# A change to a kernel

A Trainium2 kernel in raw Bass. Each change is traced through the code before it is run; then its result is given, and at the end why.

## The inputs

From the reference program:

~~~python
D_MODEL = 1024
BATCH = 1
SEQ = 512
DEPTH = 1
GRID_W = 64
CTX_LEN = 256
D_MIX = D_MODEL
D_REC = D_MIX // 2
D_ATT = D_MIX - D_REC
HEAD_DIM = 64
N_ATT_HEADS = D_ATT // HEAD_DIM
N_REC_BLOCKS = 8
REC_BLOCK = D_REC // N_REC_BLOCKS
CONV_W = 4
CONV_PAD_LEFT = 2
LRU_C = 8.0
WIN_ROWS = 8
WIN_COLS = 16
D_FF = 2816
N_MOD = 9
RES_W_FFN = 0.5
EPS = 1e-6
NEG_INF = -1e30
C_RG = D_REC
C_Q = 2 * D_REC
C_K = C_Q + D_ATT
C_V = C_K + D_ATT
D_IN = C_V + D_ATT
kernel_name = "hybrid_rglru_natten_macaron_dit_layer"
_drawn_inputs = setup_inputs
def setup_inputs(seed: int = 0) -> dict:
    key = jax.random.key(seed)
    ks = jax.random.split(key, 24)
    nrm = jax.random.normal
    f32 = jnp.float32
    lam_u = jax.random.uniform(ks[20], (DEPTH, 2, D_REC), f32, 0.9, 0.999)
    a0 = lam_u ** (1.0 / LRU_C)
    return {
        "x": nrm(ks[0], (BATCH, SEQ, D_MODEL), f32),
        "c": nrm(ks[1], (BATCH, D_MODEL), f32),
        "ctx": nrm(ks[2], (BATCH, CTX_LEN, D_MODEL), f32),
        "c_ctx": nrm(ks[3], (D_MODEL,), f32),
        "w_mod": nrm(ks[4], (DEPTH, D_MODEL, N_MOD * D_MODEL), f32) * D_MODEL ** -0.5,
        "b_mod": nrm(ks[5], (DEPTH, N_MOD * D_MODEL), f32) * 0.02,
        "norm_pre": 1.0 + 0.05 * nrm(ks[6], (DEPTH, 3, D_MODEL), f32),
        "norm_post": 1.0 + 0.05 * nrm(ks[7], (DEPTH, 3, D_MODEL), f32),
        "ffn1_w_gu": nrm(ks[8], (DEPTH, D_MODEL, 2 * D_FF), f32) * D_MODEL ** -0.5,
        "ffn1_w_down": nrm(ks[9], (DEPTH, D_FF, D_MODEL), f32) * D_FF ** -0.5,
        "ffn2_w_gu": nrm(ks[10], (DEPTH, D_MODEL, 2 * D_FF), f32) * D_MODEL ** -0.5,
        "ffn2_w_down": nrm(ks[11], (DEPTH, D_FF, D_MODEL), f32) * D_FF ** -0.5,
        "w_in": nrm(ks[12], (DEPTH, D_MODEL, D_IN), f32) * D_MODEL ** -0.5,
        "w_out": nrm(ks[13], (DEPTH, D_MIX, D_MODEL), f32) * D_MIX ** -0.5,
        "conv_w": nrm(ks[14], (DEPTH, CONV_W, D_REC), f32) * CONV_W ** -0.5,
        "conv_b": nrm(ks[15], (DEPTH, D_REC), f32) * 0.02,
        "lru_wa": nrm(ks[16], (DEPTH, 2, N_REC_BLOCKS, REC_BLOCK, REC_BLOCK), f32) * REC_BLOCK ** -0.5,
        "lru_ba": nrm(ks[17], (DEPTH, 2, D_REC), f32) * 0.02,
        "lru_wx": nrm(ks[18], (DEPTH, 2, N_REC_BLOCKS, REC_BLOCK, REC_BLOCK), f32) * REC_BLOCK ** -0.5,
        "lru_bx": nrm(ks[19], (DEPTH, 2, D_REC), f32) * 0.02,
        "lru_lambda": jnp.log(a0) - jnp.log1p(-a0),
        "na_rpb": nrm(ks[21], (DEPTH, N_ATT_HEADS, 2 * WIN_ROWS - 1, 2 * WIN_COLS - 1), f32) * 0.1,
    }
def setup_inputs(seed=0):
    import zlib
    import numpy as np
    out = dict(_drawn_inputs(seed))
    spreads = {}
    factors = {'conv_b': 3.67, 'lru_ba': 49.223, 'lru_bx': 8.0, 'na_rpb': 50.909}
    for name, (base, spread) in spreads.items():
        noise = np.random.default_rng([zlib.crc32(name.encode()), seed]).standard_normal(out[name].shape)
        drawn = base * np.exp(spread * noise) if base else spread * noise
        out[name] = __import__('jax').numpy.asarray(drawn.astype(out[name].dtype))
    for name, factor in factors.items():
        out[name] = (out[name] * factor).astype(out[name].dtype)
    return out
~~~

## The kernel

This version passes the check below. Parts that the changes do not touch are left out, as marked.

~~~python
from contextlib import ExitStack
import concourse.bass as bass
from concourse import mybir
F32 = mybir.dt.float32
F32R = mybir.dt.float32r
ALU = mybir.AluOpType
ACT = mybir.ActivationFunctionType
AX_X = mybir.AxisListType.X
P = 128
D = 1024
KC = D // P
HALF_D = D // 2
LAT, CTX = 512, 256
TOK = LAT + CTX
NLT, NCT = LAT // P, CTX // P
NTT = NLT + NCT
# ... lines 17 to 19 left out
REC = 512
RC = REC // P
GRID_W, ROWS = 64, 8
NH, DH = 8, 64
HPAIRS = NH // 2
QCOLS = 16
KCOLS = 32
NBLK = GRID_W // QCOLS
KSTART = [0, 8, 24, 32]
LOCK = ROWS * KCOLS
UNITS = 2 * NBLK
# ... lines 31 to 34 left out
SLOTS = 6
PADW = 776
# ... lines 37 to 46 left out
N_ALT, N_IN, N_OUT = 16, 20, 8
T_GATE = 2 * N_ALT
T_OUT = T_GATE + (N_IN - N_ALT)
N_MIX = T_OUT + N_OUT
# ... lines 51 to 64 left out
RAW = U_FFN1
def mix_use(n):
    return MIX[n % SLOTS], U_MIX[MIX[n % SLOTS]] + n // SLOTS
def step_tile(n):
    return 2 * n if n < N_ALT else T_GATE + n - N_ALT
def known(v):
    return isinstance(v, int)
def build(nc, x, c, ctx_in, c_ctx, w_mod, b_mod, norm_pre, norm_post, w_gu1, w_dn1, w_gu2, w_dn2,
# ... lines 73 to 81 left out
    rpb_full = nc.dram_tensor("rpb_full", (3, P, NH, LOCK), F32, kind="Internal").ap()
    with ExitStack() as ctx:
        base = 16512
        ctx.enter_context(nc.sbuf_tensor("fence", [P, (229344 - base) // 4], F32))
        def at(name, off, shape, dt=F32):
            return nc.alloc_sbuf_tensor_at(name, shape, dt, offset=base + off)
        YX_O = 0
        HH_O = YX_O + 4 * NTT * D
        HL_O = HH_O + 4 * KC * TOK
        W_O = HL_O + 4 * KC * TOK
        M_O = W_O + 3 * SLOTS * 4 * D
        S_O = M_O + 62656
        YX = at("YX", YX_O, [P, NTT, D])
        HH = at("HH", HH_O, [P, KC, TOK], F32R)
        HL = at("HL", HL_O, [P, KC, TOK], F32R)
        WR = at("WR", W_O, [P, SLOTS, D])
        WH = at("WH", W_O + SLOTS * 4 * D, [P, SLOTS, D], F32R)
        WL = at("WL", W_O + 2 * SLOTS * 4 * D, [P, SLOTS, D], F32R)
# ... lines 100 to 120 left out
        XR = at("XR", M_O, [P, RC, PADW])
        T = at("T", M_O + 12416, [P, 3, SCANW])
        Q = at("Q", M_O + 21696, [P, HPAIRS, LAT])
        K = at("K", M_O + 29888, [P, HPAIRS, TOK])
        V = at("V", M_O + 42176, [P, HPAIRS, TOK])
        GR = at("GR", M_O + 54464, [P, RC, LAT])
        XC = at("XC", M_O + 54464, [P, SCANW])
        T3 = at("T3", M_O + 54464 + 3104, [P, SCANW])
# ... lines 129 to 136 stand in the diff
        YR6 = at("YR6", M_O + 42176, [P, 6, LAT], F32R)
        YR7 = [at(f"YR7_{j}", HL_O + 4 * TOK * (6 + j), [P, LAT], F32R) for j in range(2)]
        YRH = [YR6[:, j, :] for j in range(4)]
        YRL = [YR6[:, 4, :], YR6[:, 5, :], YR7[0][:, :], YR7[1][:, :]]
        YAH = at("YAH", M_O, [P, HPAIRS, LAT], F32R)
        YAL = at("YAL", M_O + 54464, [P, HPAIRS, LAT], F32R)
# ... lines 143 to 155 stand in the diff
        def small(name, shape, dt=F32):
            t = at(name, so[0], shape, dt)
            n = 4
            for v in shape[1:]:
# ... lines 160 to 163 left out
        IDENT = small("IDENT", [P, P])
        MOD = small("MOD", [P, 72, 2])
# ... lines 166 to 169 left out
        APRE = small("APRE", [P, KC, 2])
# ... lines 171 to 177 left out
        NMX = small("NMX", [P, UNITS])
        DEN = small("DEN", [P, UNITS])
        RDEN = small("RDEN", [P, UNITS])
        PS = ctx.enter_context(nc.psum_tensor("PS", [P, 8, 512], F32))
        def sem(name):
            return ctx.enter_context(nc.semaphore(name))
        landed, hi_made, lo_made, used = ([sem(f"{n}{i}") for i in range(SLOTS)]
# ... lines 185 to 188 left out
        c_in, rows_in, rpb_zeroed, rpb_put, rpb_spread, bias_in, gw_in, stored = (sem(n) for n in (
            "c_in", "rows_in", "rpb_zeroed", "rpb_put", "rpb_spread", "bias_in", "gw_in", "stored"))
        zero_set, ident_set, mhalf_set, y_zeroed, gw_zeroed, pads_zeroed, ones_set = (sem(n) for n in (
            "zero_set", "ident_set", "mhalf_set", "y_zeroed", "gw_zeroed", "pads_zeroed", "ones_set"))
        c_turned, rows_turned, c1_made, c2_made, cs_made, c4_hi, c4_made, lam_abs, lam_exp, logc_made = (sem(n) for n in (
            "c_turned", "rows_turned", "c1_made", "c2_made", "cs_made", "c4_hi", "c4_made", "lam_abs", "lam_exp", "logc_made"))
        mrow_act, mrow_dve, mod01_turned, mod01_made, a_made, mod_own, mod_hi, mod_lo, mod_red, mod_made, mod78_made = (
            sem(n) for n in ("mrow_act", "mrow_dve", "mod01_turned", "mod01_made", "a_made", "mod_own", "mod_hi",
                             "mod_lo", "mod_red", "mod_made", "mod78_made"))
        sq_pre, sq_post, rstd_pre, rstd_post, pool_own, dve_own = (sem(n) for n in (
            "sq_pre", "sq_post", "rstd_pre", "rstd_post", "pool_own", "dve_own"))
        dg_made, turned, h_hi, h_32, h_lo, h_lo_c = (sem(n) for n in (
            "dg_made", "turned", "h_hi", "h_32", "h_lo", "h_lo_c"))
        silu_made, au_made, a_hi, a_lo = ([sem(f"{n}{r}") for r in range(2)] for n in (
            "silu_made", "au_made", "a_hi", "a_lo"))
        y_ready, y_added, diag_made, grow_ps, grow_made, ysum, yg_pool, yg_dve, resid, onesr_set = (sem(n) for n in (
            "y_ready", "y_added", "diag_made", "grow_ps", "grow_made", "ysum", "yg_pool", "yg_dve", "resid",
# ... lines 206 to 215 stand in the diff
        PRE_C, POST_C = [0, 12, 22], [6, 18, 26]
        PRE_N, POST_N = [0, NTT, 2 * NTT], [0, NTT, NTT + NLT]
        def dg(n):
            return DG5 if n == 2 else DG
        def h32(n, k):
# ... lines 221 to 228 stand in the diff
        def added_before(n):
            return n * PAIRS * 2 * NTT
        def token_halves(ntok):
            w = 384 if ntok == TOK else 512
            return [(j, slice(w * j, w * j + w), w) for j in range(ntok // w)]
        block = ctx.enter_context(nc.Block())
        @block.sync
        def _(sp):
            def load(s, u, src):
                if not known(u) or u > RAW[s]:
                    sp.wait_ge(lo_made[s], u - RAW[s])
                elif u:
                    sp.wait_ge(used[s], u)
                dst = WR[:, s, :]
                if len(src.shape) == 3:
                    dst = dst.rearrange("p (k n) -> p k n", n=src.shape[2])
# ... lines 245 to 308 left out
            def spread_bias(i):
                sp.wait_ge(rpb_put, 16 * ROWS)
                for v, first in ((0, 31), (1, 23), (2, 15)):
                    for e in range(2):
                        src = rpb_rows[:, :, :, bass.ds(i * -2 + first - e, KCOLS)].rearrange("q h r x -> q (h r) x")
                        dst = rpb_full[v, bass.ds(i * 16 + 8 * e, 8)].rearrange("q h (r x) -> q (h r) x", x=KCOLS)
# ... lines 315 to 321 left out
            for t in range(NTT):
                if t >= 2:
                    sp.wait_ge(resid, t - 1)
                sp.dma_start(XST[:, t % 2, :], x_t[t] if t < NLT else ctx_t[t - NLT]).then_inc(xst_in[t % 2], 16)
# ... lines 326 to 328 left out
            sp.wait_ge(gw_zeroed, 1)
            for g, w in ((0, lru_wa), (1, lru_wx)):
                src = w.rearrange("l d (c two) i j -> (l two) i (d c) j", two=2)
                for h in range(2):
                    dst = GW[DH * h:DH * h + DH, g].rearrange("p d c n -> p (d c) n")[:, :, DH * h:DH * h + DH]
                    sp.dma_start(dst, src[h]).then_inc(gw_in, 16)
            for t in range(6, 29):
                mix_load(t)
            s, u = mix_use(step_tile(11))
            sp.wait_ge(used[s], u + 1)
# ... lines 339 to 350 stand in the diff
                sp.wait_ge(resid, POST_N[2] + t + 1)
                sp.dma_start(out_t[t], YX[:, t, :]).then_inc(stored, 16)
            sp.wait_ge(stored, 16 * NLT)
        @block.scalar
        def _(act):
            def make_hi(s, u):
# ... lines 357 to 359 left out
                nc.scalar.activation(WH[:, s, :], WR[:, s, :], ACT.Copy).then_inc(hi_made[s], 1)
            squares = []
            def square(src, junk, col, done):
# ... lines 363 to 365 left out
                nc.scalar.activation(junk, src, ACT.Square, scale=D ** -0.5, accum_out=SS[:, col:col + 1]).then_inc(done, 1)
            def h_full(n):
                for k in range(KC):
# ... lines 369 to 377 left out
                    ins = nc.scalar.activation(h32(n, k)[:, 0:LAT], PS[:, b, 0:LAT], ACT.Identity,
                                               bias=MOD[:, m, 0:1], scale=APRE[:, k, 0:1])
                    if PRE_T[n] == NTT:
                        ins = nc.scalar.activation(h32(n, k)[:, LAT:TOK], PS[:, b + 1, 0:CTX], ACT.Identity,
                                                   bias=MOD[:, m, 1:2], scale=APRE[:, k, 1:2])
# ... lines 383 to 491 left out
            def rec_unit(r):
# ... lines 493 to 496 left out
                nc.scalar.activation(T[:, 0, :].rearrange("p (h w) -> p h w", h=2), PS[:, 4:6, 0:HSW],
                                     ACT.Sigmoid, bias=C2[:, R_BA + j:R_BA + j + 1]).then_inc(r_sig, 1)
                nc.scalar.activation(T[:, 1, :].rearrange("p (h w) -> p h w", h=2), PS[:, 6:8, 0:HSW],
                                     ACT.Sigmoid, bias=C2[:, R_BX + j:R_BX + j + 1]).then_inc(x_sig, 1)
                act.wait_ge(r_sig, r + 1)
                nc.scalar.activation(T[:, 2, :], T[:, 0, :], ACT.Exp, scale=LOGC[:, j:j + 1])
                nc.scalar.activation(T3[:, :], T[:, 0, :], ACT.Tanh, scale=LOGC[:, j:j + 1]).then_inc(r_at, 1)
                act.wait_ge(om_made, r + 1)
                nc.scalar.activation(T[:, 0, :], T[:, 0, :], ACT.Sqrt, scale=-1.0).then_inc(root, 1)
# ... lines 506 to 512 stand in the diff
                    rec_unit(REC_STEP[n])
                if n >= N_ALT:
                    if n == N_ALT:
                        act.wait_ge(scanned, 2 * RC)
# ... lines 517 to 553 stand in the diff
                make_hi(s, U_FFN2[s])
            h_full(2)
# ... lines 556 to 559 left out
        def _(pool):
# ... lines 561 to 565 left out
            def make_lo(s, u):
                pool.wait_ge(hi_made[s], u - RAW[s] + 1)
                nc.gpsimd.tensor_tensor(WL[:, s, :], WR[:, s, :], WH[:, s, :].bitcast(F32),
                                        ALU.subtract).then_inc(lo_made[s], 1)
# ... lines 570 to 635 left out
            pool.wait_ge(scanned, 2 * RC)
            nc.gpsimd.memset(ONES5[:, :], 1.0).then_inc(ones_set, 1)
            after_own(nc.gpsimd.memset(MASK[:, :, :], 0.0))
            def window(v, x0, n, base_, step, cm):
                part = MASK[:, v, x0:x0 + n]
                after_own(nc.gpsimd.affine_select(out=part, in_=part, compare_op=ALU.is_ge, fill=NEG, base=base_,
                                                  pattern=[[step, n]], channel_multiplier=cm))
            window(0, 0, 16, 64 + 7, 8, -1)
            window(0, 16, 16, 56 - 128, -8, 1)
            window(1, 0, 32, 7, 8, -1)
# ... lines 646 to 662 stand in the diff
                make_lo(s, U_FFN2[s])
            pool.wait_ge(turned, 3 * KC)
# ... lines 665 to 669 left out
        def _(pe):
            def turn(n, chunks):
                last = PRE_T[n] - 1
                def part(k, tiles):
                    for t in tiles:
                        bank, col = (2 * (k % 4), t) if t < NLT else (2 * (k % 4) + 1, t - NLT)
                        pe.wait_ge(dg_made, PRE_N[n] + t + 1)
                        ins = nc.tensor.matmul(PS[:, bank, col * P:col * P + P], YX[:, t, k * P:k * P + P],
                                               dg(n)[:, t, :], start=True, stop=True)
# ... lines 679 to 685 stand in the diff
                    part(k, [last] if k in early else range(last + 1)).then_inc(turned, 1)
            def project(s, halves, banks, wait_k=None):
# ... lines 688 to 699 left out
            def three(out_ps, lh, ll, rh, rl, first, last):
                nc.tensor.matmul(out_ps, lh, rh, start=first, stop=False)
                nc.tensor.matmul(out_ps, lh, rl, start=False, stop=False)
                return nc.tensor.matmul(out_ps, ll, rh, start=False, stop=last)
            def ffn(n, uses, B, A, Dn):
# ... lines 705 to 737 left out
                with pe.Fori(0, PAIRS, 1) as i:
                    pe.wait_ge(au_made[1], i + cb + 1)
                    up(1, i + 1, 0)
                    for q in range(2):
# ... lines 742 to 748 stand in the diff
                                c0 = 4 * m + 2 * r
                                nc.tensor.matmul(PS[:, 7, c0:c0 + 2], MH[:, r, m * P:m * P + P], ONESR[:, :],
                                                 start=True, stop=False)
                                ins = nc.tensor.matmul(PS[:, 7, c0:c0 + 2], ML[:, r, m * P:m * P + P], ONESR[:, :],
                                                       start=False, stop=True)
                        ins.then_inc(mod_red, 1)
                    for j in range(nj):
                        if n == 0 and j == 3:
                            pe.wait_ge(mod_made, i + 1)
# ... lines 758 to 763 stand in the diff
                    pe.wait_ge(lo_made[Dn[q]], uses[Dn[q]] - RAW[Dn[q]] + PAIRS + 1)
                for r in range(2):
                    pe.wait_ge(a_lo[r], cb + PAIRS + 1)
                for j in range(nj):
                    if j >= 4 and j % 2 == 0:
                        pe.wait_ge(ysum, n * NTT + j // 2 - 1)
# ... lines 770 to 803 left out
            nc.tensor.transpose(PS[:, 3, 0:N_R2], R2[0:N_R2, :], IDENT[0:N_R2, 0:N_R2]).then_inc(rows_turned, 1)
            pe.wait_ge(mrow_act, 1)
            pe.wait_ge(mrow_dve, 1)
            for m in range(2 * KC):
                ins = nc.tensor.transpose(PS[:, 4, 2 * m:2 * m + 2], MROW[0:2, m * P:m * P + P], IDENT[0:2, 0:2])
            ins.then_inc(mod01_turned, 1)
            pe.wait_ge(c2_made, 1)
            turn(0, (1,))
            pe.wait_ge(mod01_made, 1)
# ... lines 813 to 819 stand in the diff
            both = [lat, (1, slice(LAT, TOK), CTX)]
            for n in range(N_IN):
                s, u = mix_use(step_tile(n))
                pe.wait_ge(lo_made[s], u - RAW[s] + 1)
                if 2 <= n < N_ALT + 2:
                    pe.wait_ge(proj_out, n - 1)
                elif n >= N_ALT + 2:
                    pe.wait_ge(gelu_out, n - N_ALT - 1)
# ... lines 828 to 830 left out
                if n < N_ALT:
                    s, u = mix_use(step_tile(n) + 1)
                    pe.wait_ge(lo_made[s], u - RAW[s] + 1)
# ... lines 834 to 855 left out
                    ins.then_inc(gates, 1)
            pe.wait_ge(gelu_out, N_IN - N_ALT)
# ... lines 858 to 864 stand in the diff
                        src = V[:, t, k0:k0 + P]
                    else:
                        src = V[:, t, LAT + (j - 8) * P:LAT + (j - 7) * P]
                    ins = nc.tensor.transpose(PS[:, j % 4, t * P:t * P + P], src, IDENT[:, :])
                ins.then_inc(vt, 1)
# ... lines 870 to 929 stand in the diff
                ins.then_inc(used[s], 1)
            for t in range(NLT):
                tk = slice(t * P, t * P + P)
                for half in range(2):
                    col = slice(half * HALF_D, half * HALF_D + HALF_D)
                    for k in range(4):
                        s, u = mix_use(T_OUT + 4 + k)
                        if t == 0 and half == 0:
                            pe.wait_ge(lo_made[s], u - RAW[s] + 1)
# ... lines 939 to 941 left out
            pe.wait_ge(wo_done, NLT)
            for k in range(4):
                pe.nop().then_inc(used[mix_use(T_OUT + 4 + k)[0]], 1)
# ... lines 945 to 947 left out
        def _(dve):
# ... lines 949 to 1018 left out
            def post(n):
                tiles = POST_T[n]
                yb = {0: PAIRS * 2 * NTT, 2: (PAIRS + 1) * 2 * NTT + PAIRS * 2 * NLT}.get(n)
                def rest(q):
                    dve.wait_ge(rstd_post, POST_N[n] + q + 1)
                    c0 = POST_C[n] + q
                    if n == 1:
                        yg = YX[:, NLT + q % 2, :]
                        dve.wait_ge(yg_dve, yg_b + q + 1)
                    else:
                        yg = YG[:, q % 2, :]
                        if q % 2 == 0:
                            dve.wait_ge(yg_pool, yg_pb + q // 2 + 1)
                        else:
                            dve.wait_ge(yg_dve, yg_b + q // 2 + 1)
                    x0 = YX[:, q, :]
                    if n == 0:
                        dve.wait_ge(xst_in[q % 2], 16 * (q // 2 + 1))
                        x0 = XST[:, q % 2, :]
                    nc.vector.scalar_tensor_tensor(out=YX[:, q, :], in0=yg, scalar=RS[:, c0:c0 + 1], in1=x0, op0=ALU.mult,
                                                   op1=ALU.add).then_inc(resid, 1)
                def next_diagonal(q):
                    dve.wait_ge(rstd_pre, PRE_N[n + 1] + q + 1)
                    c0 = PRE_C[n + 1] + q
                    nc.vector.tensor_scalar(dg(n + 1)[:, q, :], IDENT[:, :], RS[:, c0:c0 + 1], None,
                                            ALU.mult).then_inc(dg_made, 1)
                yg_b, yg_pb = (0, NTT // 2, NTT // 2 + NLT)[n], (0, 0, NTT // 2)[n]
                for t in range(tiles):
                    if n == 1:
                        if t == 0:
                            dve.wait_ge(grow_made, n + 1)
# ... lines 1050 to 1052 left out
                        nc.vector.tensor_tensor(YX[:, NLT + t % 2, :], PS[:, 2 * t:2 * t + 2, :].rearrange("p a n -> p (a n)"),
                                                GROW5[:, :], ALU.mult).then_inc(yg_dve, 1)
                        if t >= 1:
                            next_diagonal(t - 1)
                        rest(t)
                        continue
                    dve.wait_ge(y_ready, yb + 2 * t + 2)
                    b = 4 + 2 * (t % 2)
# ... lines 1061 to 1070 stand in the diff
                        else:
# ... lines 1072 to 1077 stand in the diff
                    rest(tiles - 1)
                if n < 2:
                    next_diagonal(tiles - 1)
            dve.wait_ge(ident_set, 1)
            for t in range(NTT):
                dve.wait_ge(rstd_pre, t + 1)
                nc.vector.tensor_scalar(DG[:, t, :], IDENT[:, :], RS[:, PRE_C[0] + t:PRE_C[0] + t + 1], None,
                                        ALU.mult).then_inc(dg_made, 1)
            dve.wait_ge(used[M01[-1]], U_FFN1[M01[-1]])
            nc.vector.tensor_copy(MROW[0:2, D:2 * D].rearrange("p (a n) -> p a n", a=2), PS[0:2, 6:8, :]).then_inc(mrow_dve, 1)
# ... lines 1088 to 1116 left out
            nc.vector.scalar_tensor_tensor(out=LOGC[:, :], in0=acc, scalar=-2.0 * LRU_C, in1=mn, op0=ALU.mult,
                                           op1=ALU.add).then_inc(logc_made, 1)
# ... lines 1119 to 1126 left out
            def project_out(n):
                s, u = mix_use(step_tile(n))
                dve.wait_ge(used[s], u + 1)
                g, t, b = n // 4, n % 4, 2 * (n % 2)
                if n == 0:
                    dve.wait_ge(pads_zeroed, 1)
# ... lines 1133 to 1144 stand in the diff
                dve.wait_ge(used[s], u + 1)
                m = M8[:, (n % 2) * KC:(n % 2) * KC + KC, :]
                p4 = PS[:, 7, 0:32].rearrange("p (m a h) -> p m a h", a=2, h=2)
                if n < 2:
                    bm = C1[:, R_BMOD + 56 + (n % 2) * KC:R_BMOD + 56 + (n % 2) * KC + KC].unsqueeze(2)
# ... lines 1150 to 1152 left out
                nc.vector.tensor_tensor(m, p4[:, :, :, 1], m, ALU.add).then_inc(mod78_made, 1)
                dve.wait_ge(mod78_made, n + 1)
            def conv(cc):
# ... lines 1156 to 1158 left out
                dve.wait_ge(proj_out, cc + 1)
# ... lines 1160 to 1167 left out
            def rec_unit(r):
# ... lines 1169 to 1180 left out
                def part(t, lo, n):
                    v = t[:, lo:lo + n]
                    return v if d == 0 else v[:, ::-1]
                last = CTX0 + (CTX - 1 if d == 0 else 0)
                after_own(nc.vector.tensor_tensor_scan(part(hs, CTX0, CTX), part(a, CTX0, CTX), part(u, CTX0, CTX), 0.0,
                                                       ALU.mult, ALU.add))
                if d == 0:
                    nc.vector.tensor_tensor_scan(y, a[:, 0:LAT], u[:, 0:LAT], hs[:, last:last + 1],
                                                 ALU.mult, ALU.add).then_inc(scanned, 1)
                else:
# ... lines 1191 to 1193 left out
                    nc.vector.tensor_tensor(y, y, hs[:, 0:LAT], ALU.add).then_inc(scanned, 1)
# ... lines 1195 to 1202 left out
                    if r % 2 == 1 and r < 7:
                        conv(r // 2 + 1)
# ... lines 1205 to 1251 stand in the diff
            diagonal(2, 1, DIAG2, 0.5)
            post(2)
# ... lines 1254 to 1271 left out
~~~

## The check

Each version is built for the chip and then run in the instruction-level simulator with its race detector on. The run must end, and the outputs must be finite and agree with the reference within bounds. A version can fail by a data race, a semaphore race, a deadlock, NaN or inf, wrong values, a read of memory that it has not written, or a refusal by the build. The simulator fills memory that was never written with NaN and refuses most reads of bytes that still belong to an earlier tile.

## Change 1, to the kernel above

~~~diff
--- before.py
+++ after.py
@@ -129,8 +129,14 @@
         GW = at("GW", YX_O + 4 * NLT * D, [P, 2, 2, RC, P])
         HHf = at("HHf", HH_O, [P, KC, TOK])
         HLf = at("HLf", HL_O, [P, KC, TOK])
-        VB = HHf[:, :, 0:LAT]
-        VC = HLf[:, 0:2, 0:LAT]
+        VCL = at("VCL", W_O + 2 * 4 * D, [P, 2, LAT], F32R)
+        def v_hi(j, cols):
+            return HH[:, j, cols] if j < 8 else HL[:, j - 8, cols]
+        def v_lo(j, off, n):
+            if j >= 8:
+                return VCL[:, j - 8, off:off + n] if known(off) else VCL[:, j - 8, bass.ds(off, n)]
+            w, s, o = (WH, WL)[j // 4], 4 + (j % 4) // 2, off + LAT * (j % 2)
+            return w[:, s, o:o + n] if known(off) else w[:, s, bass.ds(o, n)]
         BIAS3 = HHf[:, :, LAT:TOK]
         BIAS0 = HLf[:, :, LAT:TOK]
         BIASM = HLf[:, 2:6, 0:LAT]
@@ -143,13 +149,17 @@
         GROW5 = at("GROW5", M_O + 8192, [P, D])
         DIAG5 = at("DIAG5", M_O + 12416, [P, 1, KC, P])
         PR = at("PR", M_O + 12416, [P, 2, LOCK + CTX])
-        PT = at("PT", M_O + 16512, [P, 2, LOCK + CTX])
+        PTH = at("PTH", M_O + 16512, [P, 2, LOCK + CTX], F32R)
+        PTL = at("PTL", W_O + 3 * 4 * D, [P, 2, LOCK + CTX], F32R)
         JUNK5 = at("JUNK5", M_O + 16512, [P, D])
         ONES5 = at("ONES5", M_O + 20608, [P, P])
         MASK = at("MASK", M_O + 21120, [P, 3, KCOLS])
-        QS = at("QS", YX_O + 4 * NLT * D, [P, LAT])
-        KS = at("KS", YX_O + 4 * NLT * D + 2048, [P, TOK])
-        ON = at("ON", YX_O + 4 * NLT * D + 5120, [P, NBLK, P])
+        qk_at = [W_O + 4 * 4 * D, W_O]
+        QH = [at(f"QH{e}", qk_at[e], [P, LAT], F32R) for e in range(2)]
+        QL = [at(f"QL{e}", qk_at[e] + 2048, [P, LAT], F32R) for e in range(2)]
+        KH = [at(f"KH{e}", qk_at[e] + 4096, [P, TOK], F32R) for e in range(2)]
+        KL = [at(f"KL{e}", YX_O + 4 * NLT * D + 3072 * e, [P, TOK], F32R) for e in range(2)]
+        ON = at("ON", YX_O + 4 * NLT * D + 6144, [P, NBLK, P])
         DG5 = at("DG5", M_O + 34816, [P, NLT, P])
         H5 = at("H5", M_O + 38080, [P, 2, LAT])
         so = [S_O]
@@ -206,10 +216,10 @@
             "onesr_set"))
         proj_out, gelu_out, xc_made, gates, r_sig, x_sig, r_at, om_made, root, scanned = (sem(n) for n in (
             "proj_out", "gelu_out", "xc_made", "gates", "r_sig", "x_sig", "r_at", "om_made", "root", "scanned"))
-        vt, vt_act, vt_dve, mask_own, bias_made, yr_f, yr_hi, yr_lo = (sem(n) for n in (
-            "vt", "vt_act", "vt_dve", "mask_own", "bias_made", "yr_f", "yr_hi", "yr_lo"))
-        qs_made, ks_made, scores, biased, maxed, exps, pt_ps, pt_made, pv, inverted, on_made, ot, ya_hi, ya_lo = (
-            sem(n) for n in ("qs_made", "ks_made", "scores", "biased", "maxed", "exps", "pt_ps", "pt_made", "pv",
+        vt, vt_hi, vt_lo, biasm_in, bias_made, biasm_made, mask_set, yr_f, yr_hi, yr_lo = (sem(n) for n in (
+            "vt", "vt_hi", "vt_lo", "biasm_in", "bias_made", "biasm_made", "mask_set", "yr_f", "yr_hi", "yr_lo"))
+        qk_hi, qk_made, scores, biased, maxed, exps, pt_ps, pt_hi, pt_lo, pv, inverted, on_made, ot, ya_hi, ya_lo = (
+            sem(n) for n in ("qk_hi", "qk_made", "scores", "biased", "maxed", "exps", "pt_ps", "pt_hi", "pt_lo", "pv",
                              "inverted", "on_made", "ot", "ya_hi", "ya_lo"))
         wo_done = sem("wo_done")
         PRE_T, POST_T = [NTT, NTT, NLT], [NTT, NLT, NLT]
@@ -221,8 +231,6 @@
             return SG[:, k % 2, :] if n < 2 else H5[:, k % 2, :]
         def y_acc(n, t):
             return YX[:, t, :] if n == 0 else Y2[:, t, :]
-        def v_dst(j):
-            return VB[:, j, :] if j < 8 else VC[:, j - 8, :]
         def ffn_counts(n):
             ntok = TOK if n == 0 else LAT
             return ntok, 2 * ntok // P, n * (FC // 2), n * (PAIRS + 1) * 2 * NTT
@@ -339,12 +347,13 @@
             sp.wait_ge(rpb_spread, 16 * 3 * QCOLS)
             sp.dma_start(BIAS0, rpb_full[0]).then_inc(bias_in, 16)
             sp.dma_start(BIAS3, rpb_full[2]).then_inc(bias_in, 16)
-            for t in range(29, N_MIX - 2):
+            for t in range(29, T_OUT + 4):
                 mix_load(t)
             s, u = mix_use(step_tile(N_IN - 1))
             sp.wait_ge(used[s], u + 1)
-            sp.dma_start(BIASM, rpb_full[1].rearrange("p (a h) n -> p a (h n)", h=2)).then_inc(bias_in, 16)
-            for t in range(N_MIX - 2, N_MIX):
+            sp.dma_start(BIASM, rpb_full[1].rearrange("p (a h) n -> p a (h n)", h=2)).then_inc(biasm_in, 16)
+            sp.wait_ge(pv, HPAIRS * UNITS)
+            for t in range(T_OUT + 4, N_MIX):
                 mix_load(t)
             ffn_loads(1, w_gu2, w_dn2, U_FFN2, B2, A2, D2)
             for t in range(NLT):
@@ -506,7 +515,7 @@
             t_hi = 6
             act.wait_ge(logc_made, 1)
             for n in range(N_IN):
-                while t_hi <= step_tile(n) + 6 and t_hi < N_MIX - 2:
+                while t_hi <= step_tile(n) + 6 and t_hi < T_OUT + 4:
                     make_hi(*mix_use(t_hi))
                     t_hi += 1
                 if n in REC_STEP:
@@ -517,37 +526,42 @@
                     s, u = mix_use(step_tile(n))
                     act.wait_ge(used[s], u + 1)
                     nc.scalar.activation(GR[:, n - N_ALT, :], PS[:, 2 * (n % 2), :], ACT.Gelu_apprx_tanh).then_inc(gelu_out, 1)
-            for j in range(0, 10, 2):
+            for j in range(10):
                 act.wait_ge(vt, j + 1)
-                nc.scalar.activation(v_dst(j), PS[:, j % 4, :], ACT.Copy).then_inc(vt_act, 1)
+                nc.scalar.activation(v_hi(j, slice(0, LAT)), PS[:, j % 4, :], ACT.Copy).then_inc(vt_hi, 1)
             for j in range(RC):
                 act.wait_ge(yr_f, j + 1)
                 nc.scalar.activation(YRH[j], XR[:, j, 2:2 + LAT], ACT.Copy).then_inc(yr_hi, 1)
             act.wait_ge(yr_lo, RC)
             grow_out(1, [(GROW5[:, :], 4)])
-            with act.Fori(0, HPAIRS, 1) as p:
-                nc.scalar.activation(QS[:, :], Q[:, bass.ds(p, 1), :].rearrange("p a n -> p (a n)"), ACT.Copy,
-                                     scale=DH ** -0.5).then_inc(qs_made, 1)
+            with act.Fori(0, HPAIRS // 2, 1) as i:
+                ub = i * (2 * UNITS)
                 def exponentials(u):
-                    act.wait_ge(maxed, p * UNITS + u + 1)
+                    act.wait_ge(maxed, ub + u + 1)
                     if u >= 2:
-                        act.wait_ge(pt_ps, p * UNITS + u - 1)
-                    nc.scalar.activation(PR[:, u % 2, :], PS[:, u % 2, :], ACT.Exp, bias=NMX[:, u:u + 1],
-                                         accum_out=DEN[:, u:u + 1]).then_inc(exps, 1)
-                def transposed(u):
-                    act.wait_ge(pt_ps, p * UNITS + u + 1)
+                        act.wait_ge(pt_ps, ub + u - 1)
+                    nc.scalar.activation(PR[:, u % 2, :], PS[:, u % 2, :], ACT.Exp, bias=NMX[:, u % UNITS:u % UNITS + 1],
+                                         accum_out=DEN[:, u % UNITS:u % UNITS + 1]).then_inc(exps, 1)
+                def transposed_hi(u):
+                    act.wait_ge(pt_ps, ub + u + 1)
                     if u >= 2:
-                        act.wait_ge(pv, p * UNITS + u - 1)
-                    nc.scalar.activation(PT[:, u % 2, :], PS[:, 2 + u % 2, :], ACT.Copy).then_inc(pt_made, 1)
+                        act.wait_ge(pv, ub + u - 1)
+                    nc.scalar.activation(PTH[:, u % 2, :], PS[:, 2 + u % 2, :], ACT.Copy).then_inc(pt_hi, 1)
+                def output_hi(e):
+                    act.wait_ge(ot, i * 2 + e + 1)
+                    nc.scalar.activation(YAH[:, bass.ds(i * 2 + e, 1), :].rearrange("p a (r c) -> p (a c) r", r=ROWS),
+                                         PS[:, 6 + e, :].rearrange("p (c r) -> p c r", r=ROWS), ACT.Copy).then_inc(ya_hi, 1)
                 exponentials(0)
-                for u in range(1, UNITS):
-                    exponentials(u)
-                    transposed(u - 1)
-                transposed(UNITS - 1)
-                act.wait_ge(ot, p + 1)
-                nc.scalar.activation(YAH[:, bass.ds(p, 1), :].rearrange("p a (r c) -> p (a c) r", r=ROWS),
-                                     PS[:, 6, :].rearrange("p (c r) -> p c r", r=ROWS), ACT.Copy).then_inc(ya_hi, 1)
-            for t in (N_MIX - 2, N_MIX - 1):
+                exponentials(1)
+                for u in range(2 * UNITS):
+                    transposed_hi(u)
+                    if u + 2 < 2 * UNITS:
+                        exponentials(u + 2)
+                    if u == UNITS + 1:
+                        output_hi(0)
+                output_hi(1)
+            act.wait_ge(pv, HPAIRS * UNITS)
+            for t in range(T_OUT + 4, N_MIX):
                 make_hi(*mix_use(t))
             post_squares(1)
             for s in B2 + A2:
@@ -646,17 +660,35 @@
             window(1, 0, 32, 120, -8, 1)
             window(2, 0, 16, 7 - 64, 8, -1)
             window(2, 16, 16, 184 - 128, -8, 1)
-            for t in range(35, T_OUT + 2):
+            nc.gpsimd.memset(DEN[:, :], 0.0).then_inc(mask_set, 1)
+            pool.wait_ge(bias_in, 32)
+            for v, b in ((0, BIAS0), (2, BIAS3)):
+                view = b.rearrange("p a (r x) -> p a r x", x=KCOLS)
+                m = MASK[:, v, :].unsqueeze(1).unsqueeze(1).broadcast_to([P, NH, ROWS, KCOLS])
+                nc.gpsimd.tensor_tensor(view, view, m, ALU.add).then_inc(bias_made, 1)
+            make_lo(*mix_use(35))
+            def heads(p):
+                e = p % 2
+                if p >= 2:
+                    pool.wait_ge(scores, UNITS * (p - 1))
+                else:
+                    for s in ((4, 5), (0, 1))[e]:
+                        pool.wait_ge(lo_made[s], mix_use((35, T_OUT + 3)[e])[1] - RAW[s] + 1)
+                nc.gpsimd.tensor_copy(QH[e][:, :], Q[:, p, :])
+                nc.gpsimd.tensor_copy(KH[e][:, :], K[:, p, :]).then_inc(qk_hi, 1)
+                pool.wait_ge(qk_hi, p + 1)
+                nc.gpsimd.tensor_tensor(QL[e][:, :], Q[:, p, :], QH[e][:, :].bitcast(F32), ALU.subtract)
+                nc.gpsimd.tensor_tensor(KL[e][:, :], K[:, p, :], KH[e][:, :].bitcast(F32), ALU.subtract).then_inc(qk_made, 1)
+            pool.wait_ge(proj_out, N_ALT)
+            heads(0)
+            for t in range(T_OUT, T_OUT + 4):
                 make_lo(*mix_use(t))
-            pool.wait_ge(bias_in, 48)
-            for v, b in ((0, BIAS0), (2, BIAS3), (1, BIASM)):
-                view = b.rearrange("p a (r x) -> p a r x", x=KCOLS)
-                n1, n2 = view.shape[1], view.shape[2]
-                m = MASK[:, v, :].unsqueeze(1).unsqueeze(1).broadcast_to([P, n1, n2, KCOLS])
-                nc.gpsimd.tensor_tensor(view, view, m, ALU.add).then_inc(bias_made, 1)
-            for t in range(T_OUT + 2, T_OUT + 6):
-                make_lo(*mix_use(t))
-            for t in (N_MIX - 2, N_MIX - 1):
+            for j in range(RC):
+                pool.wait_ge(yr_hi, j + 1)
+                nc.gpsimd.tensor_tensor(YRL[j], XR[:, j, 2:2 + LAT], YRH[j].bitcast(F32), ALU.subtract).then_inc(yr_lo, 1)
+            for p in range(1, HPAIRS):
+                heads(p)
+            for t in range(T_OUT + 4, N_MIX):
                 make_lo(*mix_use(t))
             post(1)
             for s in B2 + A2:
@@ -679,7 +711,11 @@
                     return ins
                 early = [k for k in chunks if k < 4] if n else []
                 for k in early:
-                    part(k, range(last))
+                    if n == 1 and k == 2:
+                        pe.wait_ge(ysum, NTT)
+                    part(k, range(last - 1))
+                for k in early:
+                    part(k, [last - 1])
                 for k in chunks:
                     if k >= 4:
                         pe.wait_ge(h_32, n * KC + k - 3)
@@ -742,7 +778,7 @@
                         pe.wait_ge(lo_made[Dn[q]], i + uses[Dn[q]] - RAW[Dn[q]] + 1)
                     for r in range(2):
                         pe.wait_ge(a_lo[r], i + cb + 1)
-                    if n == 0:
+                    def reduce_mod():
                         pe.wait_ge(mod_lo, i + 1)
                         for m in range(4):
                             for r in range(2):
@@ -758,6 +794,8 @@
                         if j >= 4:
                             pe.wait_ge(y_added, i * nj + ab + j - 3)
                         down_unit(j, i, 4 + j % 4).then_inc(y_ready, 1)
+                        if n == 0 and j == 0:
+                            reduce_mod()
                     pe.wait_ge(y_added, i * nj + ab + nj - 2)
                     up(0, i + 1, 4)
                 for q in range(2):
@@ -813,7 +851,6 @@
             turn(0, range(2, KC))
             ffn(0, U_FFN1, B1, A1, D1)
             pe.wait_ge(grow_made, 1)
-            pe.wait_ge(ysum, NTT)
             turn(1, range(KC))
             pe.wait_ge(h_32, 2 * KC)
             lat = (0, slice(0, LAT), LAT)
@@ -858,7 +895,7 @@
             pe.wait_ge(mod78_made, N_ALT)
             for j in range(10):
                 if j >= 4:
-                    pe.wait_ge((vt_act, vt_dve)[j % 2], (j - 4) // 2 + 1)
+                    pe.wait_ge(vt_lo, j - 3)
                 for t in range(HPAIRS):
                     if j < 8:
                         k0 = ROWS * KSTART[j // 2] + P * (j % 2)
@@ -870,60 +907,67 @@
             pe.wait_ge(r_sig, 2 * RC)
             grow(1, 1, 4, ONES5, DIAG5, 2)
             pe.wait_ge(x_sig, 2 * RC)
-            pe.wait_ge(vt_act, 5)
-            pe.wait_ge(vt_dve, 5)
-            pe.wait_ge(bias_made, 3)
-            pe.wait_ge(grow_made, 2)
-            with pe.Fori(0, HPAIRS, 1) as p:
+            pe.wait_ge(vt_lo, 10)
+            with pe.Fori(0, HPAIRS // 2, 1) as i:
+                ub = i * (2 * UNITS)
                 def score(u):
-                    b, h = u // 2, u % 2
+                    e, b, h = u // UNITS, u % UNITS // 2, u % 2
                     ph = slice(DH * h, DH * h + DH)
+                    if u % UNITS == 0:
+                        pe.wait_ge(qk_made, i * 2 + e + 1)
                     if u >= 2:
-                        pe.wait_ge(exps, p * UNITS + u - 1)
-                    q = QS[ph, b * P:b * P + P]
-                    kl = KS[ph, ROWS * KSTART[b]:ROWS * KSTART[b] + LOCK]
-                    nc.tensor.matmul(PS[:, u % 2, 0:LOCK], q, kl, start=True, stop=True)
-                    nc.tensor.matmul(PS[:, u % 2, LOCK:LOCK + CTX], q, KS[ph, LAT:TOK], start=True,
-                                     stop=True).then_inc(scores, 1)
+                        pe.wait_ge(exps, ub + u - 1)
+                    q = slice(b * P, b * P + P)
+                    for dst, keys in ((0, slice(ROWS * KSTART[b], ROWS * KSTART[b] + LOCK)), (LOCK, slice(LAT, TOK))):
+                        n = keys.stop - keys.start
+                        ins = three(PS[:, u % 2, dst:dst + n], QH[e][ph, q], QL[e][ph, q], KH[e][ph, keys],
+                                    KL[e][ph, keys], True, True)
+                    ins.then_inc(scores, 1)
                 def weighted_sum(u):
-                    b, h = u // 2, u % 2
-                    pe.wait_ge(pt_made, p * UNITS + u + 1)
+                    e, b, h = u // UNITS, u % UNITS // 2, u % 2
+                    if u == 0:
+                        pe.wait_ge(grow_made, 2)
+                    pe.wait_ge(pt_lo, ub + u + 1)
                     if u >= 2:
-                        pe.wait_ge(on_made, p * UNITS + u - 1)
+                        pe.wait_ge(on_made, ub + u - 1)
                     for j in range(4):
-                        v = (VB[:, 2 * b + j, :] if j < 2 else VC[:, j - 2, :])[:, bass.ds(p * P + DH * h, DH)]
-                        ins = nc.tensor.matmul(PS[:, 4 + h, DH * b:DH * b + DH],
-                                               PT[:, u % 2, j * P:j * P + P], v, start=(j == 0), stop=(j == 3))
+                        r = 2 * b + j if j < 2 else 6 + j
+                        off = i * (2 * P) + P * e + DH * h
+                        k = slice(j * P, j * P + P)
+                        ins = three(PS[:, 4 + h, DH * b:DH * b + DH], PTH[:, u % 2, k], PTL[:, u % 2, k],
+                                    v_hi(r, bass.ds(off, DH)), v_lo(r, off, DH), j == 0, j == 3)
                     ins.then_inc(pv, 1)
-                pe.wait_ge(qs_made, p + 1)
-                pe.wait_ge(ks_made, p + 1)
+                def turn_output(e):
+                    pe.wait_ge(on_made, ub + UNITS * (e + 1))
+                    if e == 1:
+                        pe.wait_ge(ya_lo, i * 2 + 1)
+                    for b in range(NBLK):
+                        ins = nc.tensor.transpose(PS[:, 6 + e, b * P:b * P + P], ON[:, b, :], IDENT[:, :])
+                    ins.then_inc(ot, 1)
                 score(0)
                 score(1)
-                for u in range(UNITS):
-                    pe.wait_ge(exps, p * UNITS + u + 1)
+                for u in range(2 * UNITS):
+                    pe.wait_ge(exps, ub + u + 1)
                     for j in range(4):
                         ins = nc.tensor.transpose(PS[:, 2 + u % 2, j * P:j * P + P], PR[:, u % 2, j * P:j * P + P],
                                                   IDENT[:, :])
                     ins.then_inc(pt_ps, 1)
-                    if u + 2 < UNITS:
+                    if u + 2 < 2 * UNITS:
                         score(u + 2)
+                    if u == UNITS + 1:
+                        turn_output(0)
                     if u:
                         weighted_sum(u - 1)
-                weighted_sum(UNITS - 1)
-                for b in range(NBLK):
-                    pe.wait_ge(on_made, p * UNITS + 2 * b + 2)
-                    ins = nc.tensor.transpose(PS[:, 6, b * P:b * P + P], ON[:, b, :], IDENT[:, :])
-                ins.then_inc(ot, 1)
+                weighted_sum(2 * UNITS - 1)
+                turn_output(1)
             pe.wait_ge(yr_lo, RC)
             for k in range(4):
                 s, u = mix_use(T_OUT + k)
                 pe.wait_ge(lo_made[s], u - RAW[s] + 1)
-                for j in (7, 5, 0, 1, 2, 3, 4, 6):
+                for j in range(8):
                     t, half = j // 2, j % 2
-                    if k == 0 and j == 4:
-                        pe.wait_ge(on_made, HPAIRS * UNITS)
-                    if k == 0 and j == 6:
-                        pe.wait_ge(ya_lo, HPAIRS)
+                    if k == 0 and j >= 6:
+                        pe.wait_ge(ya_lo, HPAIRS - 7 + j)
                     tk = slice(t * P, t * P + P)
                     col = slice(half * HALF_D, half * HALF_D + HALF_D)
                     ins = three(PS[:, j, :], YRH[k][:, tk], YRL[k][:, tk], WH[:, s, col], WL[:, s, col], k == 0, False)
@@ -1061,10 +1105,6 @@
                     y = y_acc(n // 2, t)
                     y2 = y.rearrange("p (a n) -> p a n", a=2)
                     nc.vector.tensor_tensor(y2, y2, PS[:, b:b + 2, :], ALU.add).then_inc(ysum, 1)
-                    if t >= 1:
-                        if t >= 2 and n < 2:
-                            next_diagonal(t - 2)
-                        rest(t - 1)
                     if t % 2 == 1:
                         if t >= 3:
                             dve.wait_ge(resid, POST_N[n] + t - 1)
@@ -1072,6 +1112,10 @@
                             dve.wait_ge(grow_made, n + 1)
                         dve.wait_ge(ysum, t + 1 + (NTT if n == 2 else 0))
                         nc.vector.tensor_tensor(YG[:, 1, :], y, GROW[:, 0 if t < NLT else 1, :], ALU.mult).then_inc(yg_dve, 1)
+                    if t >= 2 and n < 2:
+                        next_diagonal(t - 2)
+                    if t >= 1:
+                        rest(t - 1)
                 if n != 1:
                     if n < 2:
                         next_diagonal(tiles - 2)
@@ -1133,12 +1177,15 @@
                 if g == 0:
                     nc.vector.tensor_copy(XR[:, t, 2:2 + LAT], PS[:, b, :])
                     ins = nc.vector.tensor_copy(XR[:, t, 2 + CTX0:2 + CTX0 + CTX], PS[:, b + 1, 0:CTX])
+                elif g == 3:
+                    ins = nc.vector.tensor_scalar(Q[:, t, :].rearrange("p (c r) -> p r c", r=ROWS),
+                                                  PS[:, b, :].rearrange("p (r c) -> p r c", r=ROWS), DH ** -0.5, None,
+                                                  ALU.mult)
                 else:
-                    dst = (K, V, Q)[g - 1]
+                    dst = (K, V)[g - 1]
                     ins = nc.vector.tensor_copy(dst[:, t, 0:LAT].rearrange("p (c r) -> p r c", r=ROWS),
                                                 PS[:, b, :].rearrange("p (r c) -> p r c", r=ROWS))
-                    if g < 3:
-                        ins = nc.vector.tensor_copy(dst[:, t, LAT:TOK], PS[:, b + 1, 0:CTX])
+                    ins = nc.vector.tensor_copy(dst[:, t, LAT:TOK], PS[:, b + 1, 0:CTX])
                 ins.then_inc(proj_out, 1)
             def mod78_add(n):
                 s, u = mix_use(step_tile(n) + 1)
@@ -1205,47 +1252,73 @@
             diagonal(1, 1, DIAG5, 1.0)
             dve.wait_ge(h_32, 2 * KC)
             a_columns(2)
-            for j in range(1, 10, 2):
-                dve.wait_ge(vt, j + 1)
-                nc.vector.tensor_copy(v_dst(j), PS[:, j % 4, :]).then_inc(vt_dve, 1)
             dve.wait_ge(scanned, 2 * RC)
             for j in range(RC):
+                y = XR[:, j, 2:2 + LAT]
                 dve.wait_ge(gelu_out, j + 1)
-                nc.vector.tensor_tensor(XR[:, j, 2:2 + LAT], XR[:, j, 2:2 + LAT], GR[:, j, :], ALU.mult).then_inc(yr_f, 1)
-            for j in range(RC):
-                dve.wait_ge(yr_hi, j + 1)
-                nc.vector.tensor_tensor(YRL[j], XR[:, j, 2:2 + LAT], YRH[j].bitcast(F32), ALU.subtract).then_inc(yr_lo, 1)
-            dve.wait_ge(bias_made, 3)
-            with dve.Fori(0, HPAIRS, 1) as p:
-                nc.vector.tensor_copy(KS[:, :], K[:, bass.ds(p, 1), :].rearrange("p a n -> p (a n)")).then_inc(ks_made, 1)
+                nc.vector.tensor_tensor(y, y, GR[:, j, :], ALU.mult).then_inc(yr_f, 1)
+            for j in range(10):
+                if j == 8:
+                    s, u = mix_use(T_OUT)
+                    dve.wait_ge(lo_made[s], u - RAW[s] + 1)
+                dve.wait_ge(vt_hi, j + 1)
+                nc.vector.tensor_tensor(v_lo(j, 0, LAT), PS[:, j % 4, :], v_hi(j, slice(0, LAT)).bitcast(F32),
+                                        ALU.subtract).then_inc(vt_lo, 1)
+            dve.wait_ge(biasm_in, 16)
+            dve.wait_ge(mask_set, 1)
+            view = BIASM.rearrange("p a (r x) -> p a r x", x=KCOLS)
+            m = MASK[:, 1, :].unsqueeze(1).unsqueeze(1).broadcast_to([P, HPAIRS, 2 * ROWS, KCOLS])
+            nc.vector.tensor_tensor(view, view, m, ALU.add).then_inc(biasm_made, 1)
+            dve.wait_ge(biasm_made, 1)
+            dve.wait_ge(bias_made, 2)
+            s, u = mix_use(T_OUT + 1)
+            dve.wait_ge(lo_made[s], u - RAW[s] + 1)
+            with dve.Fori(0, HPAIRS // 2, 1) as i:
+                ub = i * (2 * UNITS)
                 def row_max(u):
-                    b, h = u // 2, u % 2
-                    dve.wait_ge(scores, p * UNITS + u + 1)
+                    e, b, h = u // UNITS, u % UNITS // 2, u % 2
+                    dve.wait_ge(scores, ub + u + 1)
                     if b in (0, 3):
-                        bias = (BIAS0 if b == 0 else BIAS3)[:, bass.ds(p * 2 + h, 1), :].rearrange("p a n -> p (a n)")
+                        bias = (BIAS0 if b == 0 else BIAS3)[:, bass.ds(i * 4 + 2 * e + h, 1), :].rearrange("p a n -> p (a n)")
                     else:
-                        bias = BIASM[:, bass.ds(p, 1), :].rearrange("p a n -> p (a n)")[:, LOCK * h:LOCK * h + LOCK]
+                        bias = BIASM[:, bass.ds(i * 2 + e, 1), :].rearrange("p a n -> p (a n)")[:, LOCK * h:LOCK * h + LOCK]
                     s = PS[:, u % 2, 0:LOCK].rearrange("p (x r) -> p x r", r=ROWS)
                     nc.vector.tensor_tensor(s, s, bias.rearrange("p (r x) -> p x r", r=ROWS), ALU.add).then_inc(biased, 1)
-                    dve.wait_ge(biased, p * UNITS + u + 1)
-                    nc.vector.tensor_reduce(NMX[:, u:u + 1], PS[:, u % 2, :], AX_X, ALU.max, negate=True).then_inc(maxed, 1)
+                    dve.wait_ge(biased, ub + u + 1)
+                    c0 = u % UNITS
+                    nc.vector.tensor_reduce(NMX[:, c0:c0 + 1], PS[:, u % 2, :], AX_X, ALU.max, negate=True).then_inc(maxed, 1)
+                def transposed_lo(u):
+                    dve.wait_ge(pt_hi, ub + u + 1)
+                    nc.vector.tensor_tensor(PTL[:, u % 2, :], PS[:, 2 + u % 2, :], PTH[:, u % 2, :].bitcast(F32),
+                                            ALU.subtract).then_inc(pt_lo, 1)
                 def normed(u):
-                    b, h = u // 2, u % 2
-                    dve.wait_ge(pv, p * UNITS + u + 1)
-                    nc.vector.reciprocal(RDEN[:, u:u + 1], DEN[:, u:u + 1]).then_inc(inverted, 1)
-                    dve.wait_ge(inverted, p * UNITS + u + 1)
+                    e, b, h = u // UNITS, u % UNITS // 2, u % 2
+                    c0 = u % UNITS
+                    dve.wait_ge(pv, ub + u + 1)
+                    if u == UNITS:
+                        dve.wait_ge(ot, i * 2 + 1)
+                    nc.vector.reciprocal(RDEN[:, c0:c0 + 1], DEN[:, c0:c0 + 1]).then_inc(inverted, 1)
+                    dve.wait_ge(inverted, ub + u + 1)
                     nc.vector.tensor_scalar(ON[:, b, DH * h:DH * h + DH], PS[:, 4 + h, DH * b:DH * b + DH],
-                                            RDEN[:, u:u + 1], None, ALU.mult).then_inc(on_made, 1)
-                for u in range(UNITS + 2):
-                    if u < UNITS:
-                        row_max(u)
-                    if u >= 2:
-                        normed(u - 2)
-                dve.wait_ge(ya_hi, p + 1)
-                ap = YAL[:, bass.ds(p, 1), :].rearrange("p a (r c) -> p (a c) r", r=ROWS)
-                hi = YAH[:, bass.ds(p, 1), :].rearrange("p a (r c) -> p (a c) r", r=ROWS).bitcast(F32)
-                nc.vector.tensor_tensor(ap, PS[:, 6, :].rearrange("p (c r) -> p c r", r=ROWS), hi,
-                                        ALU.subtract).then_inc(ya_lo, 1)
+                                            RDEN[:, c0:c0 + 1], None, ALU.mult).then_inc(on_made, 1)
+                def output_lo(e):
+                    dve.wait_ge(ya_hi, i * 2 + e + 1)
+                    ap = YAL[:, bass.ds(i * 2 + e, 1), :].rearrange("p a (r c) -> p (a c) r", r=ROWS)
+                    hi = YAH[:, bass.ds(i * 2 + e, 1), :].rearrange("p a (r c) -> p (a c) r", r=ROWS).bitcast(F32)
+                    nc.vector.tensor_tensor(ap, PS[:, 6 + e, :].rearrange("p (c r) -> p c r", r=ROWS), hi,
+                                            ALU.subtract).then_inc(ya_lo, 1)
+                row_max(0)
+                row_max(1)
+                for u in range(2 * UNITS):
+                    transposed_lo(u)
+                    if u + 2 < 2 * UNITS:
+                        row_max(u + 2)
+                    if u:
+                        normed(u - 1)
+                    if u == UNITS + 2:
+                        output_lo(0)
+                normed(2 * UNITS - 1)
+                output_lo(1)
             post(1)
             h_high(2)
             ffn(1, U_FFN2, B2, A2)
~~~

### Trace

**Step 1. Hunks in order.**
1. V buffers: VB/VC go. `v_hi` is HH/HL chunks. `v_lo` is WH/WL slots 4 and 5, plus `VCL` in WR slot 2.
2. `PTH`, `PTL` (WR slot 3), `QH/QL/KH` (WR slots 4,5 and 0,1), `KL` and `ON` in YX tiles 4,5.
3. Semaphores renamed; `v_dst` removed.
4. Sync: tiles 40..43 now load after `pv` 32; BIASM goes on `biasm_in`.
5. ACT: high V parts, and an attention loop of two pairs per trip.
6. Pool: mask adds for BIAS0/BIAS3, `heads(p)`, YRL.
7. PE `turn`: early parts split into `range(last - 1)`, then `[last - 1]`; `ysum` wait only for n=1, k=2.
8. PE ffn: mod reduction moves behind the first down unit.
9. PE: `ysum` wait before `turn(1)` removed; attention and out-projection order rewritten.
10. DVE: `post` reordered, Q scaled at projection, attention rewritten.

**Step 2. Sizes.** QH, QL and KH take 2048+2048+3072 = 7168 bytes, inside two 4096-byte slots. KL takes 2x3072, and ON starts at 6144 and ends at 8192, exactly YX tiles 4,5. PTH ends at 20608, where ONES5 starts. Everything fits the areas named.

**Step 3. Are the weight slots free?** MIX is left out. The waits (VCL in slot 2 on T_OUT, PTL in slot 3 on T_OUT+1, slots 0,1 on T_OUT+3) fit an order 2,3,0,1,4,5. On that order tiles 34,35 free slots 4,5, and tiles 40..43 return to slots 4,5,2,3. Sync holds those four behind `sp.wait_ge(pv, HPAIRS * UNITS)`, and ACT waits the same before its highs. Nothing contradicts this in the printed lines, though it rests on a hidden list.

**Step 4. Do Pool's `heads` overwrite live operands?** p=2 waits `scores` >= 8 and p=3 waits 16, which are all scores of pairs 0 and 1. GW under KL was last read by gates, and Pool has passed `scanned` 8. `qk_hi` is waited before the bitcast reads. These accesses are ordered.

**Step 5. Attention by hand, i=0.** PE issues scores 0,1, transposes 0, score 2. ACT runs hi(0), exp(2); DVE runs lo(0), max(2). PE trip 1 does transposes 1, score 3, sum(0) on `pt_lo` 1. Bank 2 at trip 2 was read by lo(0), which sum(0) has waited for. Trip 9: score(11), then `turn_output(0)` waits `on_made` 8, given by normed(7) in DVE trip 8. DVE trip 9 reaches normed(8) after max(11), whose score is already issued, so no cycle forms. Trip 15 is followed by sum(15) and turn_output(1) with `ya_lo` 1, given in DVE trip 10.

**Step 6. Loop edge and output banks.** At i=1 banks 0,1 are free by exps 16, bank 2 by sum(14), and bank 6 by the `ya_lo` 1 already waited. Bank 7 waits `ya_lo` 3. DEN column 0 is rewritten by exp(8) after max(8), which follows normed(4). Out-projection j=6 waits `ya_lo` 3 and j=7 waits 4. The counts hold.

**Step 7. V and masks.** `vt_lo` j-3 frees bank j%4 after both readers. VCL waits tile 36's low part. The `after_own` body is hidden; its argument is evaluated first, so its wait can only come after each instruction, and `mask_set` follows the windows. BIASM waits `biasm_in` 16.

**Step 8. `post(0)` and `turn(1)`.** YG[1] at t=3 waits `resid` t-1 = 2, from rest(1), which ran at t=2. In `turn(1)`, k=0 and 1 use banks 0..3, while post(0) reads banks 4..7. Bank 4 is first touched at k=2, behind `pe.wait_ge(ysum, NTT)`. DVE adds t=5 before `next_diagonal(3)`, so this neither races nor hangs.

**Step 9. The same split for n=2.** What guards the banks there? PRE_T[2]=4, so last=3. PRE_N[2]=12.
- Before: `part(0, range(3))` waited `dg_made` 13, 14, 15 ahead of any k=3 write.
- After: the first loop runs `part(k, range(2))`, waiting only 13 and 14, for k=0,1,2,3. These write banks 0, 2, 4, 6.

post(1) on DVE reads `PS[:, 2 * t:2 * t + 2, :]`, so t=3 reads banks 6 and 7. Its order is:
- t=2: read banks 4,5; `next_diagonal(1)` brings `dg_made` to 12+2 = 14; `rest(2)`.
- t=3: read banks 6,7; `next_diagonal(2)` brings it to 15; `rest(3)`.

So `dg_made` 14 proves only that banks 4,5 were read. PE may then issue the k=3 matmuls for tiles 0 and 1 into bank 6, columns 0..255, while the t=3 product is unread or being read. The 15 that proved the t=3 read is now waited in the second loop, after those writes.

**Step 10. Could another wait close it?** The new `ysum` wait is under `n == 1 and k == 2`. `wo_done` NLT precedes the nops; its increment is not printed, but it cannot stand for the t=3 read without a line saying so, and its name and count fit the finished output matmuls. Three lines are left out before the DVE function; they must hold the calls of `turn` and `ffn` and the decorator, leaving no visible room for a wait. `h_32` waits apply only to k>=4. Between diagonal 1 and the t=3 read, DVE still has `rest(2)`, a 1024-element operation with its own waits, so PE easily gets ahead. The PSUM page says the chip does not arbitrate a TensorE write against a VectorE read in one bank and quadrant.

**Step 11. Remaining place.** `reduce_mod` writes bank 7 after the unit in bank 4 and before j=3, which waits `mod_made` i+1. Its order against bank 7's earlier reader depends on the same preceding waits as before.

**Step 12. Weighing.** The attention rewrite traces clean, given the slot order inferred. The split in `turn` drops the only printed ordering between DVE's t=3 read of banks 6,7 and PE's early k=3 writes in the third transposition. The forecast is a report of a data race on PSUM bank 6; damaged values in token tile 3 would be its consequence.

Verdict before the run: it fails with a data race (chance of passing: 7 in 100).

### Result

The version failed with a data race.

~~~text
PsumBankConflict: PSUM bank conflict (core 0): PE WRITE(PS) and the earlier Activation READ(PS) both use PSUM bank 6, partitions 0-31, and nothing orders them: the earlier instruction is Activation instruction #377 and engine PE is only synchronized with Activation instructions through #376.
Prior Instruction I-1240 : ACT Activation wait:S[sq_pre]>=14 out=[dt.float32@JUNK5_98_set:[[1024, 128], [1, 1024]], dt.float32@SS_121_set+21:[[32, 128], [1, 1]]] in=[dt.float32@PS_set+3072:[[4096, 128], [1, 1024]], 0, 0.03125, 0] func=ActivationFunctionType.Square  update:S[sq_post]++1
Current Instruction I-5054 :  PE Matmult wait:S[dg_made]>=13 out=[dt.float32@PS_set+3072:[[4096, 128], [1, 128]]] in=[dt.float32@DG5_110_set:[[512, 128], [1, 128]], dt.float32@YX_49_set+384:[[6144, 128], [1, 128]]] start_tensor_calc=True stop_tensor_calc=True tile_size=(128, 128) tile_position=(0, 0) 
~~~

## Trying a fix

Step 9 found it. PE's `dg_made` >= 13 write at PS+3072 is k=3, tile 0, bank 6; `YX`+384 confirms it. The earlier reader named is Activation #377, the t=3 square (`SS`+21), rather than DVE's product. The k=3 write needs `dg_made` 15 first.

~~~diff
--- before.py
+++ after.py
@@ -714,4 +714,6 @@
                     if n == 1 and k == 2:
                         pe.wait_ge(ysum, NTT)
+                    if n == 2 and k == 3:
+                        pe.wait_ge(dg_made, PRE_N[n] + last)
                     part(k, range(last - 1))
                 for k in early:
~~~

The new wait is for 12 + 3 = 15, the count that preceded every k=3 write in the passing kernel. DVE raises it after its t=3 read, and the Activation square is likely covered through `rstd_pre`, as before. `next_diagonal(2)` needs nothing from the third `turn`, so no cycle forms. Chunks 0 to 2 keep the split. The remaining risk is a later fault in `ffn(1)` or the reordered `post(2)`, or wrong values, which the stop hid. Chance of passing: 88 in 100.

The patched version passed the check.

The run confirms that waiting for `dg_made` 15 before k = 3 orders bank 6, and that `ffn(1)` and `post(2)` pass; the patched version was not run on a chip. It cures the fault. The k = 3 matmuls on tiles 0 and 1 lose their head start on diagonal 15. Moving the k = 3 matmuls on tiles 0 and 1 from the first loop to k = 3's turn in the second would serve too, since k = 0 waits for 15 there first. That `rstd_pre` covers the Activation square is a guess at left-out lines, marked likely.

## Why change 1 failed

The deciding rule, in the message and the Trainium skill's PSUM page, is that two engines on one bank and quadrant must be ordered. In the passing kernel the old `part(k, range(last))` waited for diagonal 15 already at k = 0, which protected both DVE's product and the ACT square, the latter likely through unprinted waits. The page says that the chip does not arbitrate, that it reports an error and that such reads mostly return wrong data, so the fault could spoil the outputs on a chip too (not run).

The trace in hindsight. Step 9 decided it, and its counts 12 + 2 = 14 and 12 + 3 = 15 hold. The trace named DVE's product as the unordered reader; the message names ACT's square of the same tile in the same banks, which no step considered because the body of `post_squares` is left out. The missing guard is the same for both.

Step 10 rested on left-out lines around `wo_done` and the `turn` calls; the result settles that nothing there protected bank 6. Step 3's slot order and step 11's bank 7 order were inferred. The pass of the patched version supports both in the simulator only. No second fault was named.

To carry over. When a PE loop is split so that some writes come before a semaphore wait, list each PSUM bank and quadrant those writes touch and check that the remaining waits still order them after every earlier ACT and DVE read or write there, including accesses that the moved wait covered only through another engine.
